# A change to a kernel

A Trainium2 kernel in raw Bass. Each change is traced through the code before it is run; then its result is given, and at the end why.

## The inputs

From the reference program:

~~~python
D_MODEL = 1024
BATCH = 1
SEQ = 2048
DEPTH = 1
DEC_BATCH = 8
DEC_SEQ = 8
PAST_LEN = 4096
PAGE_SIZE = 128
GLA_HEADS = 8
GLA_DK = 32
GLA_DV = 64
GLA_LOW_RANK = 16
GLA_GATE_NORM = 16.0
GLA_CHUNK = 64
SWA_HEADS = 8
SWA_KV_HEADS = 2
SWA_DIM = 64
WINDOW = 128
SWA_BLOCK = 128
MIX_WIDTH = GLA_HEADS * GLA_DV + SWA_HEADS * SWA_DIM
D_FF = -(-8 * D_MODEL // (3 * 256)) * 256
PLE_DIM = 256
EPS = 1e-6
IN_SPLITS = (GLA_HEADS * GLA_DK, GLA_HEADS * GLA_DK, GLA_HEADS * GLA_DV, GLA_HEADS * GLA_DV,
             GLA_LOW_RANK, SWA_HEADS * SWA_DIM, SWA_KV_HEADS * SWA_DIM, SWA_KV_HEADS * SWA_DIM)
D_IN = sum(IN_SPLITS)
kernel_name = "hymba_gla_swa_sink_alibi_decode_step"
_drawn_inputs = setup_inputs
def setup_inputs(seed: int = 0) -> dict:
    key = jax.random.key(seed)
    ks = jax.random.split(key, 24)
    f32 = jnp.float32
    def nrm(k, shape, scale):
        return jax.random.normal(k, shape, f32) * scale
    def gain(k, n):
        return 1.0 + 0.05 * jax.random.normal(k, (DEPTH, n), f32)
    w_buf = min(WINDOW, PAST_LEN)
    return {
        "x_prompt": nrm(ks[0], (BATCH, SEQ, D_MODEL), 1.0),
        "x_sample": nrm(ks[1], (DEC_BATCH, DEC_SEQ, D_MODEL), 1.0),
        "p_prompt": nrm(ks[2], (DEPTH, BATCH, SEQ, PLE_DIM), 1.0),
        "p_sample": nrm(ks[3], (DEPTH, DEC_BATCH, DEC_SEQ, PLE_DIM), 1.0),
        "state_gla": nrm(ks[4], (DEPTH, DEC_BATCH, GLA_HEADS, GLA_DK, GLA_DV), 0.5),
        "cache_swa_k": nrm(ks[5], (DEPTH, DEC_BATCH, w_buf, SWA_KV_HEADS, SWA_DIM), 1.0),
        "cache_swa_v": nrm(ks[6], (DEPTH, DEC_BATCH, w_buf, SWA_KV_HEADS, SWA_DIM), 1.0),
        "w_pre_mix": gain(ks[7], D_MODEL),
        "w_in": nrm(ks[8], (DEPTH, D_MODEL, D_IN), D_MODEL ** -0.5),
        "gla_gate_up": nrm(ks[9], (DEPTH, GLA_LOW_RANK, GLA_HEADS * GLA_DK), GLA_LOW_RANK ** -0.5),
        "gla_gate_b": nrm(ks[10], (DEPTH, GLA_HEADS * GLA_DK), 0.1),
        "gla_norm_w": gain(ks[11], GLA_DV),
        "swa_sinks": nrm(ks[12], (DEPTH, SWA_HEADS), 1.0),
        "w_out": nrm(ks[13], (DEPTH, MIX_WIDTH, D_MODEL), MIX_WIDTH ** -0.5),
        "w_post_mix": gain(ks[14], D_MODEL),
        "w_pre_ffn": gain(ks[15], D_MODEL),
        "w_gate": nrm(ks[16], (DEPTH, D_MODEL, D_FF), D_MODEL ** -0.5),
        "w_up": nrm(ks[17], (DEPTH, D_MODEL, D_FF), D_MODEL ** -0.5),
        "w_down": nrm(ks[18], (DEPTH, D_FF, D_MODEL), D_FF ** -0.5),
        "w_post_ffn": gain(ks[19], D_MODEL),
        "w_ple_gate": nrm(ks[20], (DEPTH, D_MODEL, D_MODEL), D_MODEL ** -0.5),
        "w_ple_proj": nrm(ks[21], (DEPTH, PLE_DIM, D_MODEL), PLE_DIM ** -0.5),
    }
def setup_inputs(seed=0):
    import zlib
    import numpy as np
    out = dict(_drawn_inputs(seed))
    spreads = {}
    factors = {'swa_sinks': 2.744}
    for name, (base, spread) in spreads.items():
        noise = np.random.default_rng([zlib.crc32(name.encode()), seed]).standard_normal(out[name].shape)
        drawn = base * np.exp(spread * noise) if base else spread * noise
        out[name] = __import__('jax').numpy.asarray(drawn.astype(out[name].dtype))
    for name, factor in factors.items():
        out[name] = (out[name] * factor).astype(out[name].dtype)
    return out
~~~

## The kernel

This version passes the check below. Parts that the changes do not touch are left out, as marked.

~~~python
from contextlib import ExitStack
import numpy as np
import concourse.bass as bass
from concourse import mybir
f32 = mybir.dt.float32
f32r = mybir.dt.float32r
u32 = mybir.dt.uint32
ACT = mybir.ActivationFunctionType
ALU = mybir.AluOpType
AX = mybir.AxisListType
P = 128
D_MODEL, SEQ, DEC_BATCH, DEC_SEQ, PLE_DIM, D_FF = 1024, 2048, 8, 8, 256, 2816
HEADS, DK, DV, LOW_RANK, KV_HEADS, SWA_DIM, WINDOW = 8, 32, 64, 16, 2, 64, 128
GATE_NORM, EPS = 16.0, 1e-6
CHUNKS = 4
PT = SEQ // CHUNKS
TILES = PT // P
NT = CHUNKS * TILES
DB = 2
NS = DEC_BATCH // DB
DT = DB * DEC_SEQ
SAMPLE = DEC_BATCH * DEC_SEQ
WIDE = PT + SAMPLE
HW = WIDE // 2
KM = D_MODEL // P
KF = D_FF // P
# ... lines 27 to 33 left out
ZQ, ZK, ZV, ZSQ, ZSK, ZSV, ZG, ZN = 0, 2, 4, 8, 12, 13, 14, 16
# ... lines 35 to 37 left out
def wide(c):
    return c == CHUNKS - 1
def width(c):
    return WIDE if wide(c) else PT
FB = [list(range(f, min(f + 4, KF))) for f in range(0, KF, 4)]
# ... lines 43 to 48 stand in the diff
        out.append(("g", f))
        out.append(("u", f))
# ... lines 51 to 62 left out
FFN = ffn_units()
# ... lines 64 to 66 left out
PLE_ORDER = [("proj", 0)] + [("ple", m) for m in range(4)] + [("proj", 1)] + [("ple", m) for m in range(4, 8)]
# ... lines 68 to 70 left out
OUT_K = [4, 5, 0, 1, 2, 3, 6, 7]
# ... lines 72 to 87 left out
    order = PLE_ORDER if not wide(c) else [("proj", 0), ("proj", 1)] + [("ple", m) for m in range(KM)]
# ... lines 89 to 96 left out
UNITS, FIRST, BOUNDS = [], {}, {}
# ... lines 98 to 102 left out
G0 = [0]
# ... lines 104 to 106 left out
GROUP = {(_u.kind, _u.c, _m) + ((_u.groups[0][1][0][0] // 4,) if _u.kind == "dn" else ()): G0[_n] + _i
         for _n, _u in enumerate(UNITS) for _i, (_m, _) in enumerate(_u.groups)}
def done(n):
    return G0[n + 1]
def phase_done(kind, c):
    return G0[BOUNDS[(kind, c)][1]]
PARTS = [4 if (u.kind, u.c) == ("z", 1) else 2 for u in UNITS]
# ... lines 114 to 137 left out
ADDS = ["M0", "P0", "M1", "P1", "M2", "P2", "M3", "P3"]
BESIDE = [[] for _ in range(NPART + 1)]
def beside(kind, c, i, *step):
    p = part_of(kind, c, i)
    assert p <= NPART
    BESIDE[p].append(step)
def norm_steps(kind, c, name, sq, mean, nm, per=2, sp=None):
# ... lines 145 to 149 left out
    for i in range(0, KM, per):
        ks = list(range(i, i + per))
# ... lines 152 to 154 left out
def tile_steps(kind, c, first, stride, tiles, gap=14):
    last = 0
    for i, t in enumerate(tiles):
        n = 16 if t < NT else 11
        off = gap * min(i, TILES) + 9 * max(0, i - TILES)
        for s in range(n):
            last = first + int((off + s) * stride)
            beside(kind, c, last, "tile", t, s)
    return last
def chunk_tiles(c):
    return list(range(c * TILES, c * TILES + TILES)) + (list(range(NT, NT + NS)) if wide(c) else [])
def head_steps(kind, c, first, of):
    for part in range(2 if wide(of) else 1):
        for s in range(9):
            beside(kind, c, first, "head", of, part, s)
            first += 1
    return first
def gate_steps(kind, c, first, of):
# ... lines 173 to 224 stand in the diff
    beside("ple", 3, 2, "ln", "P3")
    beside("ple", 3, 3, "newt", "P3")
    for i in range(4):
        for s in ("nm", "sp"):
            beside("ple", 3, 3, s, "P3", [2 * i, 2 * i + 1])
# ... lines 230 to 232 left out
        self.sem, self.a, self.b = sem, a, b
# ... lines 234 to 237 left out
def build(nc, A, O):
    ctx = ExitStack()
    with ctx:
        def sb(name, shape, dt=f32):
            return ctx.enter_context(nc.sbuf_tensor(name, shape, dt))
        def sem(name):
            return ctx.enter_context(nc.semaphore(name))
        w_raw = [sb(f"w_raw{s}", [P, KM * P]) for s in range(2)]
        wh = [sb(f"wh{s}", [P, KM * P], f32r) for s in range(2)]
        wl = [sb(f"wl{s}", [P, KM * P], f32r) for s in range(2)]
# ... lines 248 to 259 left out
        bias_dec = sb("bias_dec", [P, P + DT])
        sinks = sb("sinks", [P, HEADS])
        sink_dec = sb("sink_dec", [P, 1])
        ta = sb("ta", [P, WIDE])
        tb = sb("tb", [P, WIDE])
# ... lines 265 to 271 stand in the diff
        vsp = [sb(f"vsp{s}", [P, P]) for s in range(2)]
        kdec = sb("kdec", [P, DB, 2, P + DT])
        vdec = sb("vdec", [P, DB, P])
        vdn = sb("vdn", [P, P])
        ke2 = sb("ke2", [P, DB, 2, DT])
# ... lines 277 to 285 left out
        def put(region, offset, name, shape, dt=f32, over=0):
            n = int(np.prod(shape[1:])) * 4
            assert offset + n <= SZ[region] + over, (name, offset + n, SZ[region])
            return nc.alloc_sbuf_tensor_at(name, shape, dt, offset=start[region] + offset)
        n_, w_ = KM * PT * 4, KM * WIDE * 4
# ... lines 291 to 293 left out
        dh, dl = put("R", 0, "dh", [P, KM, PT], f32r), put("R", n_, "dl", [P, KM, PT], f32r)
        dh3, dl3 = put("R", 0, "dh3", [P, KM, WIDE], f32r), put("R", w_, "dl3", [P, KM, WIDE], f32r)
        gh = put("C", 0, "gh", [P, 4, PT], f32r)
        gl = put("C", 4 * PT * 4, "gl", [P, 4, PT], f32r)
        gh3 = put("R", 0, "gh3", [P, 4, WIDE], f32r)
# ... lines 299 to 304 stand in the diff
        p_raw = put("R", 2 * n_, "p_raw", [P, KP, PT])
        ph = put("R", 2 * n_ + 2 * PT * 4, "ph", [P, KP, PT], f32r)
        pl = put("R", 2 * n_ + 4 * PT * 4, "pl", [P, KP, PT], f32r)
        pjb = put("R", 2 * n_ + 6 * PT * 4, "pjb", [P, 4, PT])
        mixO = put("O", 0, "mixO", [P, KM, WIDE])
# ... lines 310 to 313 left out
        class Scratch:
            def __init__(self):
                self.used = 0
            def __call__(self, name, shape, dt=f32):
                o = self.used
# ... lines 319 to 326 stand in the diff
        qd = [r(f"qd{i}", [P, 2, 4, P // 2]) for i in range(2)]
        A_t = r("A_t", [P, HEADS, P])
# ... lines 329 to 335 left out
        sc_at = r.used
        sc = r("sc", [P, 2, 4, 2, P])
        pt = [sc[:, hf, :, :, :].rearrange("p m g k -> p (m g k)").rearrange("p (g n) -> p g n", g=2)
              for hf in range(2)]
        scd = put("R", sc_at, "scd", [P, P + DT])
# ... lines 341 to 346 stand in the diff
        tj = [h(f"tj{i}", [P, 4, n]) for i, n in enumerate(HP)]
        hsq = [h(f"hsq{i}", [P, 4, n]) for i, n in enumerate(HP)]
        hrs = [h(f"hrs{i}", [P, 4, n]) for i, n in enumerate(HP)]
        hu = [h(f"hu{i}", [P, 4, n]) for i, n in enumerate(HP)]
        ps = ctx.enter_context(nc.psum_tensor("ps", [P, 8, 512], f32))
# ... lines 352 to 354 left out
        hd = [nc.dram_tensor(f"hd{c}", [P, KM, width(c)], f32).ap() for c in range(CHUNKS)]
# ... lines 356 to 361 left out
        def halves(c):
            return [(i, slice(i * HW, i * HW + HW)) for i in range(2)] if wide(c) else [(0, slice(0, PT))]
# ... lines 364 to 370 left out
        def norm_src(name, k):
            kind, c = name[0], int(name[1])
            if kind == "X":
                return x3[:, k, :] if c == 3 else mixF[:, k, :]
            return mF(c, k) if kind == "P" else mixO[:, k, 0:width(c)]
        def x_chunk(t, c, k):
            n = width(c)
            return A[t][:, KM * PT * c + k * n:KM * PT * c + (k + 1) * n]
        def tokens(t):
            return slice((t % TILES) * P, (t % TILES) * P + P) if t < NT else \
                slice(PT + (t - NT) * DT, PT + (t - NT + 1) * DT)
# ... lines 382 to 399 left out
        first_in, consts_in, consts_set = sem("first_in"), sem("consts_in"), sem("consts_set")
        w_in = [sem(f"w_in{s}") for s in range(2)]
        w_hi, w_lod, w_lop = sem("w_hi"), sem("w_lod"), sem("w_lop")
        gd = sem("group_done")
# ... lines 404 to 410 stand in the diff
        zt_in = [sem(f"zt_in{s}") for s in range(2)]
        og_in, p_in, y_out = sem("og_in"), sem("p_in"), sem("y_out")
        kd_in, sv_in, s_out, last_out = sem("kd_in"), sem("sv_in"), sem("s_out"), sem("last_out")
        a_sq, v_ss, t_mean, a_guess, v_newt = sem("a_sq"), sem("v_ss"), sem("t_mean"), sem("a_guess"), sem("v_newt")
        v_nm, v_res, a_hi, a_lo = sem("v_nm"), sem("v_res"), sem("a_hi"), sem("a_lo")
        p_hi, p_lo = sem("p_hi"), sem("p_lo")
        a_sig, a_gh, v_gl = sem("a_sig"), sem("a_gh"), sem("v_gl")
        v_pg, v_y = sem("v_pg"), sem("v_y")
        t_lr, a_lr, t_gate, v_ga, a_ga, v_gf = (sem("t_lr"), sem("a_lr"), sem("t_gate"), sem("v_ga"), sem("a_ga"),
                                               sem("v_gf"))
        h_sq, h_tanh, h_mean, h_guess, h_gg, h_newt, h_o = (sem("h_sq"), sem("h_tanh"), sem("h_mean"), sem("h_guess"),
                                                           sem("h_gg"), sem("h_newt"), sem("h_o"))
# ... lines 423 to 455 left out
        def evicted(g):
            return ev[g % 2], g // 2 + 1
# ... lines 458 to 461 left out
        def split_val(name, k):
            ks = OUT_K if name[0] == "O" else list(range(KM))
            return SPLITS.index(name) * KM + ks.index(k) + 1
        def add_at(name, k):
            return ADDS.index(name) * KM + k + 1
        Z_VAL, val = {}, [0] * 4
        for c in range(CHUNKS):
            for j in range(N_Z):
                before = val[j % 4]
                val[j % 4] += 32 if wide(c) and j < ZG else 16
# ... lines 472 to 478 stand in the diff
        H_O = {c: 4 * (max(i for i, x in enumerate(H_ORD) if x[0] == c) + 1) for c in range(CHUNKS)}
        SPLIT_FREE = {"X0": 0, "X1": 0, "O0": phase_done("z", 1), "X2": phase_done("z", 0), "F0": phase_done("out", 0),
                      "O1": GROUP[("u", 0, KF - 1)] + 1, "P0": phase_done("z", 2), "X3": phase_done("ple", 0),
                      "F1": phase_done("out", 1), "O2": GROUP[("u", 1, KF - 1)] + 1, "P1": phase_done("z", 3),
                      "F2": phase_done("out", 2), "O3": GROUP[("u", 2, KF - 1)] + 1, "P2": phase_done("ple", 1),
# ... lines 484 to 488 left out
        loads = [(head_w[:], A["head_w"]), (ident[:], A["ident"]), (head_mask[:], A["head_mask"]),
# ... lines 490 to 494 left out
        def _(sp):
            def load_weights(n):
                sp.dma_start(w_raw[n % 2][:], A["w"][UNITS[n].w, :, :]).then_inc(w_in[n % 2], 16)
            def load_x(c, k):
                dst = x3[:, k, :] if wide(c) else mixF[:, k, :]
                sp.dma_start(dst, x_chunk("x", c, k)).then_inc(x_in[k], 16)
            def load_tile(t):
                if t == NT:
                    for s in range(4):
                        sp.wait_ge(z_out[s], Z_END[3][s])
                    sp.dma_start(zts[:, :, :], zds).then_inc(zt_in[0], 16)
                    return
# ... lines 507 to 515 stand in the diff
                    sp.dma_start(kw[t % 2][:, :, :], zd[:, ZSK, a * P:(a + 2) * P]
                                 .rearrange("p (h n) -> p h n", h=2)).then_inc(zt_in[t % 2], 16)
# ... lines 518 to 532 stand in the diff
                                 A["cache_kT"][rows(g), s * DB * P:(s + 1) * DB * P]
                                 .rearrange("p (b n) -> p b n", b=DB)).then_inc(kd_in, 16)
            def load_state(s):
                sp.dma_start(vdec[:, :, :], A["cache_vr"][:, s * DB * P:(s + 1) * DB * P]
                             .rearrange("p (b n) -> p b n", b=DB)).then_inc(sv_in, 16)
                for hh in range(4):
                    r_ = slice(DK * hh, DK * hh + DK)
# ... lines 540 to 542 left out
            def evict(n, i):
                u = UNITS[n]
                m, g = u.groups[i][0], G0[n] + i
                if u.kind == "z":
                    src = zst[m % 4]
                    sp.wait_ge(*evicted(g))
                    if m >= ZG:
                        sp.dma_start(ogd[u.c][:, m - ZG, :], src[:, 0:width(u.c)]).then_inc(z_out[m % 4], 16)
                        return
                    sp.dma_start(zd[:, m, u.c * PT:(u.c + 1) * PT], src[:, 0:PT]).then_inc(z_out[m % 4], 16)
                    if wide(u.c):
                        sp.dma_start(zds[:, m, :], src[:, PT:WIDE]).then_inc(z_out[m % 4], 16)
                if u.kind == "ple":
                    sp.wait_ge(v_y, u.c * KM + m + 1)
                    sp.dma_start(x_chunk_out(u.c, m), mF(u.c, m)).then_inc(y_out, 16)
            def x_chunk_out(c, k):
# ... lines 559 to 570 stand in the diff
                    if p_qe.at(t, 0) > 0:
# ... lines 572 to 577 stand in the diff
                        load_keys(0)
                        load_state(0)
                    if s == 15:
                        sp.wait_ge(p_s.sem, p_s.at(t, 2))
                        for hh in range(4):
                            r_ = slice(DK * hh, DK * hh + DK)
                            sp.dma_start(O["state_p"][r_, :, :], S[r_, :, DV * hh:DV * hh + DV]).then_inc(last_out, 16)
                if t >= NT:
# ... lines 586 to 589 left out
                    if s == 10:
                        sp.wait_ge(p_s.sem, p_s.at(t, 2 * DB))
                        for hh in range(4):
                            r_ = slice(DK * hh, DK * hh + DK)
# ... lines 594 to 601 left out
            def step(what, *a):
                if what == "xload":
# ... lines 604 to 610 stand in the diff
                elif what == "tile":
                    tile(*a)
                elif what == "head" and a[2] == 0:
# ... lines 614 to 620 left out
                elif what == "gate" and a[1] in (6, 8):
                    c, s = a
                    q = (s - 6) // 2
                    sp.wait_ge(v_gf, 4 * c + 2 * q + 2)
# ... lines 625 to 640 stand in the diff
                        sp.wait_ge(a_lo, split_val("F3", KM - 1))
                    else:
                        sp.wait_ge(h_o, H_O[c + 1])
                    n, o = width(c), KP * PT * c
                    dst = p_raw3[:, :, :] if wide(c) else p_raw[:, :, :]
                    sp.dma_start(dst, A["p"][:, o:o + KP * n].rearrange("p (k t) -> p k t", k=KP)).then_inc(p_in, 16)
            for dst, src in first_loads:
                sp.dma_start(dst, src).then_inc(first_in, 16)
            load_weights(0)
# ... lines 650 to 657 stand in the diff
            load_weights(2)
            for n in range(NU + 1):
# ... lines 660 to 668 left out
            sp.dma_start(O["kv"][:, :, 0:P], zd[:, ZSK:ZSV + 1, SEQ - P:SEQ]).then_inc(last_out, 16)
            sp.dma_start(O["kv"][:, :, P:P + SAMPLE], zds[:, ZSK:ZSV + 1, :]).then_inc(last_out, 16)
            sp.dma_start(O["k_keep"], A["cache_k"][:, DEC_SEQ:, :]).then_inc(last_out, 16)
            sp.dma_start(O["v_keep"], A["cache_v"][:, DEC_SEQ:, :]).then_inc(last_out, 16)
            sp.wait_ge(last_out, 16 * 8)
            sp.wait_ge(s_out, 64 * NS)
            sp.wait_ge(y_out, 16 * KM * CHUNKS)
        @block.gpsimd
        def _(gp):
# ... lines 678 to 716 left out
            def diagonal(t):
                w = tw(t)
                gp.wait_ge(a_vt.sem, a_vt.at(t, 3))
                if t_o.at(t, 0) > 0:
                    gp.wait_ge(t_o.sem, t_o.at(t, 0))
                TT(A_t[0:w, :, 0:w], ident[0:w, 0:w].rearrange("p (a i) -> p a i", a=1).broadcast_to([w, HEADS, w]),
                   lane(dsb[0:w, :], HEADS).broadcast_to([w, HEADS, w]), ALU.mult).then_inc(p_A.sem, 1)
            def queries(t):
                w = tw(t)
                if t_o.at(t, 0) > 0:
                    gp.wait_ge(t_o.sem, t_o.at(t, 0))
                gp.wait_ge(a_eg.sem, a_eg.at(t, 1))
                TT(qe[:, :, 0:w], zs(t, ZQ, ZQ + 2), eg[:, :, 0:w], ALU.mult).then_inc(p_qe.sem, 1)
            def state(t):
                gp.wait_ge(t_o.sem, t_o.at(t, 1))
                for n, (b, r_) in enumerate(spans(t)):
                    gp.wait_ge(v_um.sem, v_um.at(t, b + 1))
# ... lines 734 to 736 left out
                    gp.wait_ge(p_s.sem, p_s.at(t, 2 * n + 1))
                    TT(s_, s_, (um1 if b else um)[:, :, :], ALU.add).then_inc(p_s.sem, 1)
            def tile(t, s):
# ... lines 740 to 745 stand in the diff
                elif s == 1:
                    products(t)
# ... lines 748 to 763 left out
                    state(t)
            for k in range(KM):
# ... lines 766 to 772 stand in the diff
                        split(n + 1)
                    for s in BESIDE[p]:
# ... lines 775 to 777 left out
        def _(act):
# ... lines 779 to 785 left out
            def split(n):
                act.wait_ge(w_in[n % 2], 16 * (n // 2 + 1))
                if n >= 2:
                    act.wait_ge(gd, done(n - 2))
                A_(wh[n % 2][:], w_raw[n % 2][:], ACT.Copy).then_inc(w_hi, 1)
# ... lines 791 to 1109 left out
        def _(dve):
# ... lines 1111 to 1153 left out
            def add_squares(name, ks):
                n = width(int(name[1]))
                for k in ks:
# ... lines 1157 to 1161 left out
                    V.tensor_tensor(ssq[:, 0:n], ssq[:, 0:n], sq[k % 2][:, 0:n], ALU.add).then_inc(v_ss, 1)
            def newton(name):
# ... lines 1164 to 1172 left out
                V.scalar_tensor_tensor(rs[:, 0:n], u, -3.0, rs[:, 0:n], ALU.add, ALU.mult).then_inc(v_newt, 1)
            def apply(name, ks):
# ... lines 1175 to 1178 left out
                for k in ks:
                    if kind == "F":
                        dve.wait_ge(h_out[k], 16 * (c + 1))
                    src = norm_src(name, k)
                    V.scalar_tensor_tensor(src, src, cols[:, wcol + k:wcol + k + 1], rs[:, 0:n], ALU.mult, ALU.mult
# ... lines 1184 to 1194 stand in the diff
                for k in ks:
                    src = mixO[:, k, 0:width(c)] if kind == "O" else norm_src(name, k)
                    if name == "O3" and k == KM - 2:
                        dve.wait_ge(gd, phase_done("ffn", 2))
                    dve.wait_ge(a_hi, split_val(name, k))
                    V.tensor_tensor(lo[:, k, :], src, hi[:, k, :].bitcast(f32), ALU.subtract).then_inc(a_lo, 1)
            def gate(c, s):
                n = width(c)
# ... lines 1203 to 1208 stand in the diff
                                    ).then_inc(v_ga, 1)
# ... lines 1210 to 1226 left out
            def head(c, part, s):
# ... lines 1228 to 1230 left out
                for jj in range(2):
# ... lines 1232 to 1236 left out
                    elif s == 4:
                        dve.wait_ge(h_guess, 4 * i + 2 + jj + 1)
                        V.tensor_tensor(u_[:, js, :], r_[:, js, :], r_[:, js, :], ALU.mult).then_inc(h_newt, 1)
                    elif s == 5:
                        dve.wait_ge(h_newt, 6 * i + jj + 1)
                        V.scalar_tensor_tensor(u_[:, js, :], head_mean(part, jj), cols[:, C_EPS:C_EPS + 1], u_[:, js, :],
                                               ALU.add, ALU.mult).then_inc(h_newt, 1)
# ... lines 1244 to 1247 left out
                    elif s == 7:
                        dve.wait_ge(h_newt, 6 * i + 4 + jj + 1)
                        dve.wait_ge(h_gg, 2 * i + jj + 1)
                        V.tensor_tensor(r_[:, js, :], r_[:, js, :], t_[:, js, :], ALU.mult).then_inc(h_o, 1)
                    elif s == 8:
                        dve.wait_ge(h_o, 4 * i + jj + 1)
                        V.scalar_tensor_tensor(mix[:, js, :], mix[:, js, :], cols[:, C_HN:C_HN + 1], r_[:, js, :],
                                               ALU.mult, ALU.mult).then_inc(h_o, 1)
# ... lines 1256 to 1261 stand in the diff
            def decay(t, l):
                i, w = level_index(t, l), tw(t)
# ... lines 1264 to 1388 left out
            def step(what, *a):
# ... lines 1390 to 1403 left out
                elif what == "psplit":
                    c, = a
                    dve.wait_ge(p_hi, c + 1)
                    if wide(c):
                        src, hi, lo = p_raw3[:, :, :], ph3[:, :, :], pl3[:, :, :]
                    else:
                        src, hi, lo = p_raw[:, :, :], ph[:, :, :], pl[:, :, :]
                    V.tensor_tensor(lo, src, hi.bitcast(f32), ALU.subtract).then_inc(p_lo, 1)
            for b in zeroed:
                V.memset(b[(slice(None),) * len(b.shape)], 0.0).then_inc(consts_set, 1)
# ... lines 1414 to 1422 left out
            add_squares("X0", range(KM))
            split(0)
# ... lines 1425 to 1431 stand in the diff
                        evict(*e)
                    if n + 1 < NU and p == PART0[n]:
# ... lines 1434 to 1439 left out
        def _(pe):
            MM, TR = nc.tensor.matmul, nc.tensor.transpose
# ... lines 1442 to 1447 left out
            def dense(n, part):
                u = UNITS[n]
                first = n in FIRST.values() or (u.kind == "ple" and UNITS[n - 1].kind == "proj")
                lo_, hi_ = 8 * part // PARTS[n], 8 * (part + 1) // PARTS[n]
                xh, xl = operand(u)
# ... lines 1453 to 1482 stand in the diff
                pe.wait_ge(v_ss, ss_at(name, KM - 2))
                for src, first in ((ssq, True), (sq[(KM - 1) % 2], False)):
                    for hh, r_ in halves(c):
                        out = ps[:, hh, 0:r_.stop - r_.start]
                        last = MM(out, mean_w[:], src[:, r_], start=first, stop=not first)
                last.then_inc(t_mean, 1)
            def gate(c, s):
                if s == 0:
# ... lines 1491 to 1494 left out
                    for k in range(KM):
                        pe.wait_ge(a_lo, split_val(f"X{c}", k))
                        for x, (ww, xx) in enumerate(((lrh, hi), (lrh, lo), (lrl, hi))):
                            for hh, r_ in halves(c):
                                last = MM(ps[0:LOW_RANK, b + hh, 0:r_.stop - r_.start], ww[:, k, :], xx[:, k, r_],
                                          start=(k == 0 and x == 0), stop=(k == KM - 1 and x == 2))
                    last.then_inc(t_lr, 1)
# ... lines 1502 to 1511 left out
            def head(c, part, s):
# ... lines 1513 to 1517 left out
                for j in range(4):
# ... lines 1519 to 1524 left out
                    last = MM(out, head_w[:], hsq[part][:, j, :], start=True, stop=True)
                    if j % 2:
                        last.then_inc(h_mean, 1)
            def level(t, l):
# ... lines 1529 to 1536 left out
                for q in range(2):
                    last = MM(ps[0:w, i % 2, q * 4 * rt:(q + 1) * 4 * rt].rearrange("p (h i) -> p h i", h=4),
                              kd[i % 2][:, q, 0:w], qd[i % 2][:, q, :, 0:rt], start=True, stop=True)
# ... lines 1540 to 1545 stand in the diff
                    if t % TILES == 0:
                        for g in first_groups(t):
                            pe.wait_ge(*evicted(g))
                        if t // TILES == 0:
# ... lines 1550 to 1552 left out
                for m in (2 * rnd, 2 * rnd + 1):
                    for g in range(2):
                        last = MM(score_bank(m, g), zt[t % 2][rows(g), ZSQ + m, :], kw[t % 2][rows(g), :, :],
                                  start=True, stop=True)
                last.then_inc(t_sc.sem, 1)
# ... lines 1558 to 1661 left out
            def sample_tile(t, s):
# ... lines 1663 to 1682 left out
                elif s == 7:
                    pe.wait_ge(a_norm.sem, a_norm.at(t, 1))
                    TR(ps[:, 4, 0:P], scd[:, 0:P], ident[:])
                    TR(ps[0:DT, 4, P:2 * P], scd[:, P:P + DT], ident[:]).then_inc(t_pt.sem, 1)
                elif s == 8:
                    out_gla(t)
                elif s == 9:
                    pe.wait_ge(v_um.sem, v_um.at(t, DB))
                    pe.wait_ge(a_pt.sem, a_pt.at(t, 2))
                    for b in range(DB):
                        out = ps[:, 2, 32 * b:32 * b + 32]
                        for g in range(2):
                            i = 32 * (2 * b + g)
                            MM(out[rows(g), :], vdec[:, b, rows(g)], ptd[:, i:i + 32], start=True, stop=False)
                            last = MM(out[rows(g), :], vdn[0:DT, rows(g)], ptd[0:DT, P + i:P + i + 32], start=False,
                                      stop=True)
                    last.then_inc(t_pv.sem, 1)
            def step(what, *a):
                if what == "mean":
                    mean(*a)
                elif what == "gate":
                    gate(*a)
                elif what == "head":
# ... lines 1706 to 1712 stand in the diff
                for p in range(PART0[n], PART0[n + 1] if n < NU else NPART + 1):
                    if n < NU:
# ... lines 1715 to 1717 left out
def constants():
# ... lines 1719 to 1731 left out
    first = dist.copy()
# ... lines 1733 to 1753 left out
def kernel(**inputs):
# ... lines 1755 to 1758 left out
        F = prompt.shape[-1]
# ... lines 1760 to 1766 left out
    def as_units(w):
        K, M = w.shape
# ... lines 1769 to 1778 left out
    ffn = []
# ... lines 1780 to 1787 left out
    proj = as_units(a["w_ple_proj"][0]).reshape(2, 4, P, PLE_DIM).transpose(0, 2, 1, 3).reshape(2, P, D_MODEL)
    ple = as_units(a["w_ple_gate"][0])
# ... lines 1790 to 1841 left out
~~~

## The check

Each version is built for the chip and then run in the instruction-level simulator with its race detector on. The run must end, and the outputs must be finite and agree with the reference within bounds. A version can fail by a data race, a semaphore race, a deadlock, NaN or inf, wrong values, a read of memory that it has not written, or a refusal by the build. The simulator fills memory that was never written with NaN and refuses most reads of bytes that still belong to an earlier tile. The race detector takes semaphore waits and drains, with what follows from them, as order. Queue order serves between TensorE's matmuls and transposes, except in the row-tile case below; on another engine it does not order a compute instruction's write after an earlier compute instruction's read, whatever the distance. It also counts as data races, when nothing orders them, two engines on one PSUM bank and 32-partition quadrant, reads included; two matmuls from different row tiles of one tiling mode into one bank and quadrant; and two Pool instructions in which different Q7 cores both read or both write the same 16 partitions, the cores being counted from each operand's start partition. A wait on an engine's compute instruction covers its earlier compute instructions. Most reads of SBUF or PSUM bytes last written under another tensor's name are refused, padding included.

## Change 1, to the kernel above

~~~diff
--- before.py
+++ after.py
@@ -43,6 +43,11 @@
 class Unit:
     def __init__(self, kind, c, w, groups):
         self.kind, self.c, self.w, self.groups = kind, c, w, groups
+        n = len(groups[0][1])
+        if kind == "dn" and n == 2:
+            self.order = [(i + a, j) for i in range(0, len(groups), 2) for j in range(n) for a in range(2)]
+        else:
+            self.order = [(i, j) for i in range(len(groups)) for j in range(n)]
 def ffn_units():
     out = []
     def pair(f):
@@ -173,52 +178,67 @@
     for s in range(9):
         beside(kind, c, first + s, "gate", of, s)
 def o_split(c):
-    for i in range(2):
-        beside("out", c, 0, "sp", f"O{c}", OUT_K[4 * i:4 * i + 4])
+    early = 0 if c == 0 else KM - 2 if wide(c) else KM
+    if early:
+        beside("ffn", c - 1, 2 * len(FFN) - 2, "sp", f"O{c}", OUT_K[0:early])
+    if early < KM:
+        beside("out", c, 0, "sp", f"O{c}", OUT_K[early:])
 def schedule():
     beside("z", 0, 0, "xload", 1)
     gate_steps("z", 0, 1, 0)
     norm_steps("z", 0, "X1", 7, 10, 13, sp=True)
     gate_steps("z", 0, 22, 1)
-    t = tile_steps("z", 1, 4, 1, chunk_tiles(0))
+    beside("z", 0, 31, "tload", 0)
+    t = tile_steps("z", 1, 1, 1, chunk_tiles(0))
     beside("z", 1, 30, "xload", 2)
     t = head_steps("z", 1, t + 1, 0)
     o_split(0)
     norm_steps("out", 0, "X2", 1, 4, 8, sp=True)
     gate_steps("z", 2, 1, 2)
+    beside("z", 2, 0, "rload", "M0")
+    beside("z", 2, 31, "tload", TILES)
     norm_steps("z", 2, "M0", 2, 5, 9)
     norm_steps("z", 2, "F0", 14, 17, 20, sp=True)
-    t = tile_steps("ffn", 0, 8, 1.9, chunk_tiles(1))
+    t = tile_steps("ffn", 0, 2, 1.9, chunk_tiles(1))
     t = head_steps("ffn", 0, t + 1, 1)
     beside("ffn", 0, t, "pload", 0)
     beside("ffn", 0, t + 4, "psplit", 0)
     o_split(1)
-    beside("out", 1, 0, "xload", 3)
+    beside("out", 1, 0, "rload", "P0")
     norm_steps("out", 1, "P0", 1, 4, 8, sp=True)
+    beside("ple", 0, 0, "rload", "M1")
+    beside("ple", 0, 2, "xload", 3)
     norm_steps("ple", 0, "M1", 1, 3, 6)
     norm_steps("ple", 0, "X3", 10, 12, 15)
     beside("z", 3, 0, "sp", "X3", list(range(KM)))
     gate_steps("z", 3, 1, 3)
+    beside("z", 3, 31, "tload", 2 * TILES)
     norm_steps("z", 3, "F1", 3, 6, 9, sp=True)
-    t = tile_steps("ffn", 1, 8, 1.9, chunk_tiles(2))
+    t = tile_steps("ffn", 1, 2, 1.9, chunk_tiles(2))
     t = head_steps("ffn", 1, t + 1, 2)
     beside("ffn", 1, t, "pload", 1)
     beside("ffn", 1, t + 4, "psplit", 1)
     o_split(2)
+    beside("out", 2, 0, "rload", "P1")
     norm_steps("out", 2, "P1", 1, 4, 8, sp=True)
+    beside("ple", 1, 0, "rload", "M2")
+    beside("ple", 1, 15, "tload", 3 * TILES)
     norm_steps("ple", 1, "M2", 1, 3, 6)
     norm_steps("ple", 1, "F2", 10, 12, 15, sp=True)
-    t = tile_steps("ffn", 2, 4, 1.1, chunk_tiles(3))
+    t = tile_steps("ffn", 2, 2, 1.1, chunk_tiles(3))
     t = head_steps("ffn", 2, t + 1, 3)
     assert t <= 2 * len(FFN), t
     beside("out", 3, 0, "pload", 2)
+    beside("out", 3, 0, "rload", "P2")
     o_split(3)
     norm_steps("out", 3, "P2", 1, 4, 8, sp=True)
     beside("out", 3, 6, "psplit", 2)
+    beside("ple", 2, 0, "rload", "M3")
     norm_steps("ple", 2, "M3", 1, 3, 6)
     norm_steps("ple", 2, "F3", 10, 12, 15, sp=True)
     beside("ffn", 3, 8, "pload", 3)
     beside("ffn", 3, 12, "psplit", 3)
+    beside("ffn", 3, 2 * len(FFN) - 4, "rload", "P3")
     for ks in (list(range(4)), list(range(4, 8))):
         beside("ple", 3, 0, "sq", "P3", ks)
     beside("ple", 3, 2, "mean", "P3")
@@ -265,7 +285,6 @@
         sq = [sb(f"sq{s}", [P, WIDE]) for s in range(2)]
         ssq = sb("ssq", [P, WIDE])
         rs = sb("rs", [P, WIDE])
-        xs = [sb(f"xs{s}", [P, WIDE]) for s in range(3)]
         S = sb("S", [P, 2, 4 * DV])
         Sd = sb("Sd", [P, DB, 2, 4 * DV])
         kw = [sb(f"kw{s}", [P, 2, P]) for s in range(2)]
@@ -299,6 +318,8 @@
         gl3 = put("R", 4 * WIDE * 4, "gl3", [P, 4, WIDE], f32r)
         mixF3 = put("R", w_, "mixF3", [P, KM, WIDE])
         x3 = put("C", 0, "x3", [P, KM, WIDE])
+        res_m = put("B", 0, "res_m", [P, KM, WIDE])
+        res_p = put("C", 0, "res_p", [P, KM, WIDE])
         zst = [put("C", i * WIDE * 4, f"zst{i}", [P, WIDE]) for i in range(4)]
         ga = [put("C", (4 + 2 * q) * WIDE * 4, f"ga{q}", [P, WIDE]) for q in range(2)]
         gb = [put("C", (5 + 2 * q) * WIDE * 4, f"gb{q}", [P, WIDE]) for q in range(2)]
@@ -319,8 +340,8 @@
                 self.used += -(-int(np.prod(shape[1:])) * 4 // 32) * 32
                 return put("R", o, name, shape, dt)
         r = Scratch()
-        zt = [r(f"zt{s}", [P, ZN, P]) for s in range(2)]
-        zts = put("R", 0, "zts", [P, ZN, SAMPLE])
+        zt = [put("R", 2 * w_ + s * ZN * P * 4, f"zt{s}", [P, ZN, P]) for s in range(2)]
+        zts = put("R", 2 * w_, "zts", [P, ZN, SAMPLE])
         qm = r("qm", [P, 2, 4, P])
         e_lev = [r(f"e_lev{i}", [P, 2, P]) for i in range(3)]
         kd = [r(f"kd{i}", [P, 2, P]) for i in range(2)]
@@ -341,6 +362,7 @@
         ptd = put("R", sc_at + 1024, "ptd", [P, 2 * P])
         um1 = put("R", sc_at + 2048, "um1", [P, 2, 4 * DV])
         ktok2 = put("R", sc_at + 4096, "ktok2", [P, DB, 2 * P])
+        assert r.used <= 2 * w_
         h = Scratch()
         HP = [PT, SAMPLE]
         og = [h(f"og{i}", [P, 4, n]) for i, n in enumerate(HP)]
@@ -404,7 +426,7 @@
         ev = [sem(f"evicted{s}") for s in range(2)]
         x_first = [sem(f"x_first{k}") for k in range(KM)]
         x_in = [sem(f"x_in{k}") for k in range(KM)]
-        xs_in = [sem(f"xs_in{s}") for s in range(3)]
+        r_in = [sem(f"r_in{k}") for k in range(KM)]
         h_out = [sem(f"h_out{k}") for k in range(KM)]
         z_out = [sem(f"z_out{s}") for s in range(4)]
         g_out = [sem(f"g_out{q}") for q in range(2)]
@@ -472,7 +494,11 @@
                 Z_VAL[(c, j)] = (before, val[j % 4])
         Z_END = {c: [max(Z_VAL[(c, j)][1] for j in range(N_Z) if j % 4 == s) for s in range(4)]
                  for c in range(CHUNKS)}
+        Z_MID = {c: [max(Z_VAL[(c, j)][1] for j in range(ZG) if j % 4 == s) for s in range(4)]
+                 for c in range(CHUNKS)}
         G_VAL = {c: 16 * (c + 1) + (16 if wide(c) else 0) for c in range(CHUNKS)}
+        def region_free(t):
+            return phase_done(*{0: ("z", 0), 1: ("z", 2), 2: ("z", 3), 3: ("ple", 1)}[t // TILES])
         def zt_val(t):
             return 32 * (t // 2 + 1) if t < NT else 32 * (NT // 2) + 16
         H_ORD = [(c, part) for c in range(CHUNKS) for part in range(2 if wide(c) else 1)]
@@ -507,9 +533,11 @@
                 c = t // TILES
                 if t % TILES == 0:
                     for s in range(4):
-                        sp.wait_ge(z_out[s], Z_END[c][s])
+                        sp.wait_ge(z_out[s], Z_MID[c][s])
                     for q in range(2):
                         sp.wait_ge(g_out[q], G_VAL[c])
+                    if t == 3 * TILES:
+                        sp.wait_ge(gd, GROUP[("proj", 1, KM - 1)] + 1)
                 sp.dma_start(zt[t % 2][:, :, :], zd[:, :, t * P:(t + 1) * P]).then_inc(zt_in[t % 2], 16)
                 a = max(t - 1, 0)
                 if t:
@@ -518,15 +546,22 @@
                 else:
                     sp.dma_start(kw[0][:, :, :], zd[:, ZSK:ZSK + 1, 0:P].broadcast_to([P, 2, P])
                                  ).then_inc(zt_in[0], 16)
-            def load_residual(j):
-                name, k = ADDS[j // KM], j % KM
+            def load_residual(name):
                 c = int(name[1])
-                if j >= 3:
-                    sp.wait_ge(v_res, j - 2)
-                if name[0] == "P":
-                    sp.wait_ge(h_out[k], 16 * (c + 1))
-                src = hd[c][:, k, :] if name[0] == "P" else x_chunk("x", c, k)
-                sp.dma_start(xs[j % 3][:, 0:width(c)], src).then_inc(xs_in[j % 3], 16)
+                if name[0] == "M":
+                    sp.wait_ge(gd, phase_done("out", c))
+                elif wide(c):
+                    sp.wait_ge(gd, GROUP[("u", c, KF - 1)] + 1)
+                else:
+                    sp.wait_ge(gd, phase_done("ffn", c))
+                for k in range(KM):
+                    if name[0] == "P":
+                        sp.wait_ge(h_out[k], 16 * (c + 1))
+                        src = hd[c][:, k, :]
+                    else:
+                        src = x_chunk("x", c, k)
+                    dst = res_p if name[0] == "P" else res_m
+                    sp.dma_start(dst[:, k, 0:width(c)], src).then_inc(r_in[k], 16)
             def load_keys(s):
                 for g in range(2):
                     sp.dma_start(kdec[rows(g), :, g, 0:P],
@@ -559,12 +594,6 @@
                 n = width(c)
                 return O["y"][:, KM * PT * c + k * n:KM * PT * c + (k + 1) * n]
             def tile(t, s):
-                if t < NT and s == 0 and t % TILES == 0:
-                    before = {0: ("z", 0), 1: ("z", 2), 2: ("z", 3), 3: ("ple", 1)}[t // TILES]
-                    sp.wait_ge(gd, phase_done(*before))
-                    if t >= 2 * TILES:
-                        sp.wait_ge(v_pg, KM * (t // TILES - 1))
-                    load_tile(t)
                 if t < NT and s == 3 and (t % TILES < TILES - 1 or t == NT - 1):
                     if v_lev.at(t, 0) > 0:
                         sp.wait_ge(v_lev.sem, v_lev.at(t, 0))
@@ -572,6 +601,8 @@
                         sp.wait_ge(p_qe.sem, p_qe.at(t, 0))
                     if t_sc.at(t, 0) > 0:
                         sp.wait_ge(t_sc.sem, t_sc.at(t, 0))
+                    if t in (2 * TILES, 3 * TILES):
+                        sp.wait_ge(v_pg, KM * (t // TILES - 1))
                     load_tile(t + 1)
                 if t == NT - 1:
                     if s == 4:
@@ -604,7 +635,7 @@
                     c, = a
                     for k in range(KM):
                         if wide(c):
-                            sp.wait_ge(gd, phase_done("ffn", 0))
+                            sp.wait_ge(v_res, add_at("P0", k))
                         else:
                             sp.wait_ge(a_lo, split_val(f"X{c - 1}", k))
                         load_x(c, k)
@@ -625,16 +656,16 @@
                     sp.dma_start(zd[:, ZG + q, c * PT:(c + 1) * PT], ga[q][:, 0:PT]).then_inc(g_out[q], 16)
                     if wide(c):
                         sp.dma_start(zds[:, ZG + q, :], ga[q][:, PT:WIDE]).then_inc(g_out[q], 16)
-                elif what == "nm" and a[0][0] in "MP":
+                elif what == "nm" and a[0][0] == "M":
                     name, ks = a
                     c = int(name[1])
                     for k in ks:
-                        if name[0] == "M":
-                            sp.wait_ge(v_res, add_at(name, k))
-                            sp.dma_start(hd[c][:, k, :], mixO[:, k, 0:width(c)]).then_inc(h_out[k], 16)
-                        j = ADDS.index(name) * KM + k + 3
-                        if j < KM * len(ADDS):
-                            load_residual(j)
+                        sp.wait_ge(v_res, add_at(name, k))
+                        sp.dma_start(hd[c][:, k, :], mixO[:, k, 0:width(c)]).then_inc(h_out[k], 16)
+                elif what == "rload":
+                    load_residual(*a)
+                elif what == "tload":
+                    load_tile(*a)
                 elif what == "pload":
                     c, = a
                     if wide(c):
@@ -650,8 +681,6 @@
             load_weights(1)
             for dst, src in loads:
                 sp.dma_start(dst, src).then_inc(consts_in, 16)
-            for j in range(3):
-                load_residual(j)
             sp.wait_ge(consts_set, N_SET)
             sp.wait_ge(w_lod, 1)
             sp.wait_ge(w_lop, 1)
@@ -740,6 +769,9 @@
                 sample = t >= NT
                 if s == 0:
                     z_there(t)
+                    if t < NT and t % TILES == 0:
+                        gp.wait_ge(gd, region_free(t))
+                        gp.wait_ge(consts_in, 16 * len(loads))
                     diff(t, 0)
                     diff(t, 1)
                     ends(t)
@@ -766,7 +798,6 @@
                 gp.dma_start(mixF[:, k, :], x_chunk("x", 0, k)).then_inc(x_first[k], 16)
             gp.wait_ge(consts_set, N_SET)
             split(0)
-            gp.wait_ge(consts_in, 16 * len(loads))
             for n in range(NU + 1):
                 for p in range(PART0[n], PART0[n + 1] if n < NU else NPART + 1):
                     if n + 1 < NU and p == PART0[n]:
@@ -1184,11 +1215,11 @@
                                            ).then_inc(v_nm, 1)
                 if kind in "MP":
                     for k in ks:
-                        j = ADDS.index(name) * KM + k
                         src = norm_src(name, k)
-                        dve.wait_ge(xs_in[j % 3], 16 * (j // 3 + 1))
+                        dve.wait_ge(r_in[k], 16 * (ADDS.index(name) + 1))
                         dve.wait_ge(v_nm, i * KM + k + 1)
-                        V.tensor_tensor(src, src, xs[j % 3][:, 0:n], ALU.add).then_inc(v_res, 1)
+                        V.tensor_tensor(src, src, (res_m if kind == "M" else res_p)[:, k, 0:n], ALU.add
+                                        ).then_inc(v_res, 1)
             def small(name, ks):
                 kind, c = name[0], int(name[1])
                 hi, lo = split_at(name)
@@ -1203,6 +1234,8 @@
                 def pre(q):
                     dve.wait_ge(t_gate, 2 * c + q + 1)
                     b = 2 if wide(c) else 6 - 2 * q
+                    if c == 0 and q == 0:
+                        dve.wait_ge(consts_in, 16 * len(loads))
                     if c:
                         dve.wait_ge(g_out[q], G_VAL[c - 1])
                     V.tensor_scalar(flat(ga[q][:, 0:n], c), banks(b, c), cols[:, C_GB + q:C_GB + q + 1], None, ALU.add
@@ -1256,6 +1289,8 @@
             def masked_queries(t):
                 w = tw(t)
                 dve.wait_ge(zt_in[t % 2 if t < NT else 0], zt_val(min(t, NT)))
+                if t < NT and t % TILES == 0:
+                    dve.wait_ge(gd, region_free(t))
                 for q in range(2):
                     V.tensor_tensor(qm[:, q, :, 0:w], zs(t, ZQ + q, ZQ + q + 1).broadcast_to([P, 4, w]),
                                     lane(head_mask[:, :], 4).broadcast_to([P, 4, w]), ALU.mult).then_inc(v_qm.sem, 1)
@@ -1425,7 +1460,6 @@
             newton("X0")
             apply("X0", range(KM))
             small("X0", range(KM))
-            dve.wait_ge(consts_in, 16 * len(loads))
             for n in range(NU + 1):
                 for p in range(PART0[n], PART0[n + 1] if n < NU else NPART + 1):
                     for e in EVICT[p]:
@@ -1453,30 +1487,28 @@
                 if part == 0:
                     pe.wait_ge(w_lod, n + 1)
                     pe.wait_ge(w_lop, n + 1)
-                b = 0
-                for i, (m, ks) in enumerate(u.groups):
-                    g = G0[n] + i
-                    for j, (k, blk) in enumerate(ks):
-                        if lo_ <= b < hi_:
-                            if j == 0:
-                                if g >= 2:
-                                    pe.wait_ge(*evicted(g - 2))
-                                if u.kind == "proj" and i == 0:
-                                    pe.wait_ge(p_lo, u.c + 1)
-                            if first and u.kind in ("z", "out", "g", "ple"):
-                                pe.wait_ge(a_lo, split_val({"z": "X", "out": "O", "g": "F", "ple": "P"}[u.kind] + str(u.c), k))
-                            if u.kind == "dn" and i == 0:
-                                pe.wait_ge(v_gl, u.c * KF + k + 1)
-                            kk = k % 4 if u.kind == "dn" else k
-                            w_ = slice(blk * P, blk * P + P)
-                            for x, (ww, xx) in enumerate(((wh, xh), (wh, xl), (wl, xh))):
-                                for hh, r_ in halves(u.c):
-                                    out = ps[:, 4 + 2 * (g % 2) + hh, 0:HW] if wide(u.c) else ps[:, 5 + 2 * (g % 2), :]
-                                    last = MM(out, ww[n % 2][:, w_], xx[:, kk, r_], start=(j == 0 and x == 0),
-                                              stop=(j == len(ks) - 1 and x == 2))
-                            if j == len(ks) - 1:
-                                last.then_inc(gd, 1)
-                        b += 1
+                for b in range(lo_, hi_):
+                    i, j = u.order[b]
+                    m, ks = u.groups[i]
+                    (k, blk), g = ks[j], G0[n] + i
+                    if j == 0:
+                        if g >= 2:
+                            pe.wait_ge(*evicted(g - 2))
+                        if u.kind == "proj" and i == 0:
+                            pe.wait_ge(p_lo, u.c + 1)
+                    if first and u.kind in ("z", "out", "g", "ple"):
+                        pe.wait_ge(a_lo, split_val({"z": "X", "out": "O", "g": "F", "ple": "P"}[u.kind] + str(u.c), k))
+                    if u.kind == "dn" and i == 0:
+                        pe.wait_ge(v_gl, u.c * KF + k + 1)
+                    kk = k % 4 if u.kind == "dn" else k
+                    w_ = slice(blk * P, blk * P + P)
+                    for x, (ww, xx) in enumerate(((wh, xh), (wh, xl), (wl, xh))):
+                        for hh, r_ in halves(u.c):
+                            out = ps[:, 4 + 2 * (g % 2) + hh, 0:HW] if wide(u.c) else ps[:, 5 + 2 * (g % 2), :]
+                            last = MM(out, ww[n % 2][:, w_], xx[:, kk, r_], start=(j == 0 and x == 0),
+                                      stop=(j == len(ks) - 1 and x == 2))
+                    if j == len(ks) - 1:
+                        last.then_inc(gd, 1)
             def mean(name):
                 c = int(name[1])
                 pe.wait_ge(a_sq, sq_at(name, KM - 1))
@@ -1540,6 +1572,8 @@
                 last.then_inc(t_lev.sem, 1)
             def prompt_scores(t, rnd):
                 if rnd == 0:
+                    if t == 0:
+                        pe.wait_ge(consts_in, 16 * len(loads))
                     pe.wait_ge(zt_in[t % 2], zt_val(t))
                     if a_pt.at(t, 0) > 0:
                         pe.wait_ge(a_pt.sem, a_pt.at(t, 0))
@@ -1706,7 +1740,6 @@
                     head(*a)
                 elif what == "tile":
                     (prompt_tile if a[0] < NT else sample_tile)(*a)
-            pe.wait_ge(consts_in, 16 * len(loads))
             pe.wait_ge(consts_set, N_SET)
             mean("X0")
             for n in range(NU + 1):
~~~

### Trace

1. The hunks, in order.
   - `Unit` gains `order`; two-k `dn` units interleave pairs of groups (PSUM banks by `g % 2`).
   - `schedule` and `o_split`: O1 and O2 are split at the end of the preceding ffn, and O3 in part. Explicit `rload` and `tload` steps appear, and the tiles start earlier.
   - The three `xs` buffers go. `res_m` (region B, offset 0) and `res_p` (region C, offset 0), each [P, 8, 576], replace them.
   - `zt` and `zts` move to R offset `2 * w_`, with `assert r.used <= 2 * w_`.
   - `xs_in[3]` becomes `r_in[8]`. `Z_MID` and `region_free` are new.
   - SP: `load_tile` waits `Z_MID`; `load_residual` takes a name; the wait block at tile s == 0 goes, and `v_pg` moves to s == 3. `xload 3` waits `v_res`.
   - Pool and DVE gain `region_free` waits at first tiles. The `consts_in` waits move to first uses.
   - PE `dense` loops over `u.order`.

2. `order`. A two-k `dn` unit has 8 blocks and 4 groups: (0,0),(1,0),(0,1),(1,1),(2,0)... Part 0 covers blocks 0 to 3, which are groups 0 and 1 whole. Do two open groups share a bank? Narrow chunks use `5 + 2 * (g % 2)`, banks 5 and 7; the wide chunk uses 4,5 and 6,7. Each group keeps its own bank and its own `start`. `gd` still rises in group order. `v_gl` at i == 0 is waited for both k values before any later group uses them. Closed.

3. `zt` in R. `n_` = 16384 and `w_` = 18432, so `2 * w_` = 36864. Each `zt` is 16*128*4 = 8192 bytes, ending at 53248. `pjb` already ends at 32768 + 12288 + 8192 = 53248, so the region is large enough. `zt0` (36864 to 45056) lies on `ph` and `pl`, and `zt1` lies exactly on `pjb`. Part of `r` is left out, so the `r.used` sum cannot be formed.

4. Can `tload 8` overwrite `ph`/`pl` of chunk 0 while PE reads them? It stands at ("z", 3, 31). By then SP has waited `evicted(g)` for z 3 groups, which PE computes after ple 0. Tile 9 goes into `zt1` over `pjb`, behind `v_pg` >= 8, the count for chunk 0. For t = 12, SP waits `GROUP[("proj", 1, KM - 1)] + 1`, and tile 13 waits `v_pg` >= 16. Closed.

5. `Z_MID`. Slot `m % 4` of `z_out` rises again for the og columns, m >= 14. Could an og increment meet the `Z_MID` wait early? `Z_VAL` keeps a `before` value for reuse of `zst[m % 4]`, but the line that uses it is left out. `g_out` is ordered visibly: `pre(q)` waits `G_VAL[c - 1]` before rewriting `ga`. The og load of `head` at s == 0 is also left out, so its own wait cannot be seen. Nothing failing is printed here.

6. `r_in[k]`. Adds come in the order M0, P0, M1, ..., waits are 16 to 128, and the rloads stand in the same order. P loads also wait `h_out[k]`, which follows the M add that consumed the previous increment. `xload 3` writes `x3[:, k]` over `res_p[:, k]` and waits `v_res` at P0's k, so that overwrite is closed.

7. `res_m` in B waits `phase_done("out", c)`, the end of PE's reads of O there. The F split that reuses B follows the M add on DVE, through the norm of F. No failure is printed.

8. `res_p` in C: who else holds C? `gh` has bytes 0 to 8192, `gl` 8192 to 16384, and `x3`, `zst`, `ga` and `gb` are there too. `res_p` writes k at 2304*k for 2048 bytes when narrow, so it covers nearly all of `gh`/`gl`. For P0 and P1, `phase_done("ffn", c)` frees `gh`/`gl`. The next ACT write of `gh` follows DVE's add through `a_lo` of F and then `gd`. Those two close.

9. P2 is loaded at ("out", 3, 0), behind `phase_done("ffn", 2)` and `h_out`. Is anything else live in C during out 3? The DVE split has an untouched line: `if name == "O3" and k == KM - 2: dve.wait_ge(gd, phase_done("ffn", 2))`. O3 as a whole is already free at `GROUP[("u", 2, KF - 1)] + 1`, which ends PE's reads of F2. What PE still reads between that point and the end of ffn 2 is `gh` and `gl`, for the `dn` units. So `lo[:, 6]` and `lo[:, 7]` of O3 land on `gh`/`gl`, in C.

10. The sizes agree. A wide hi/lo pair takes 2*18432 = 36864 bytes; a narrow pair takes 32768. `put` has an `over` argument for running past a region. A wide lo at `w_` has k = 6 at 18432 + 6*2304 = 32256 to 34560 and k = 7 up to 36864. If B is 32768 bytes with C next, those rows spill into C bytes 0 to 4096. The lines placing them are left out, but the diff repeats the fact twice: O3's early split stops at `KM - 2`, and P3's load into `res_p` waits for the last `u` of chunk 3, the last reader of F3, although ffn 3 keeps `gh3`/`gl3` in R.

11. Follow out 3. After `gd` reaches `phase_done("ffn", 2)`, DVE writes O3 `lo` for k = 6 and 7. PE reads both in every out unit, 8 units in all. At the same `gd` value SP issues `dst[:, k, 0:width(c)]` for P2: k = 0 to bytes 0 to 2048 of C, and k = 1 to 2304 to 4352. Is there a wait between them? `load_residual` for c = 2 takes the `else` branch, which waits only ffn 2, then `h_out[k]` >= 48, which comes from M2's store. Neither follows DVE's O3 write or PE's out 3 reads. P2's add belongs to out 3 parts 8 onward, so the DMA is not held back either. The old code put P2 in `xs`, clear of C.

12. Remaining: `consts_in`. PE waits at `t == 0`, Pool at the first tile, DVE at gate 0; ACT is unchanged. `norm_steps` needs of `cols` cannot be fully followed, as `first_loads` is left out. The `tload` at ("z", 0, 31) stands after unit 13 has finished at part 27 and after gate 1 at part 30, so no stall is visible.

13. Weighing. The P2 residual DMA into `res_p` and O3's lo rows 6 and 7 share bytes in C with no order between DMA and DVE write, or DMA and PE reads. This holds on every schedule. A read of those bytes under the other name, or wrong sums, would follow from the same overlap, but the unordered accesses are met first. The forecast is a data race; the remaining doubt is the hidden placement of the wide pair.

Verdict before the run: it fails with a data race (chance of passing: 14 in 100).

### Result

The version failed with a data race.

~~~text
RaceCondition: Single-core race (core 0)
WRITE(res_p_64) without proper synchronization with prior op READ(bl3_52) which is PE instruction #9427, but this WRITE is only synchronized with PE instructions through #9388. The current op is SDMA packets on HWDGE queue of SP (qSPDynamicHW) engines 0,1,2,3,4,5,6,7,8,9,10,11,12,13,14,15 (#621 on engine 0).
Prior Instruction I-24354 :  PE Matmult out=[dt.float32@ps_set+2048:[[4096, 128], [1, 288]]] in=[dt.float32r@bl3_52_set+3456:[[4608, 128], [1, 288]], dt.float32r@wh0_set+768:[[1024, 128], [1, 128]]] start_tensor_calc=False stop_tensor_calc=False tile_size=(128, 128) tile_position=(0, 0) 
Current Instruction I-1634 :  SP DMACopy wait:S[h_out0]>=48 out=[dt.float32@res_p_64_set:[[4608, 128], [1, 512]]] in=[dt.float32@hd2_set:[[4096, 128], [1, 512]]] queue=qSPDynamicHW mode=Copy oob_is_err=True cce_op=AluOpType.bypass single_packet=False ant_dge_precooked=True  update:S[r_in0]+=16
~~~

## Trying a fix

Steps 9 to 11 found this fault: `res_p` row 0 takes P2 from `hd2` behind `h_out0` >= 48, while PE #9427 reads `bl3` row 6 (3456 = 6 * 576). Waiting for out 3 would likely block evictions, so rows 0 and 1 need bytes outside C; the space of `xs` serves.

~~~diff
--- before.py
+++ after.py
@@ -286,4 +286,5 @@
         ssq = sb("ssq", [P, WIDE])
         rs = sb("rs", [P, WIDE])
+        res_x = sb("res_x", [P, 2, PT])
         S = sb("S", [P, 2, 4 * DV])
         Sd = sb("Sd", [P, DB, 2, 4 * DV])
@@ -391,4 +392,8 @@
         def mF(c, k):
             return mixF3[:, k, :] if wide(c) else mixF[:, k, :]
+        def res_row(name, k):
+            if name == "P2" and k < 2:
+                return res_x[:, k, :]
+            return (res_m if name[0] == "M" else res_p)[:, k, 0:width(int(name[1]))]
         def norm_src(name, k):
             kind, c = name[0], int(name[1])
@@ -561,6 +566,5 @@
                     else:
                         src = x_chunk("x", c, k)
-                    dst = res_p if name[0] == "P" else res_m
-                    sp.dma_start(dst[:, k, 0:width(c)], src).then_inc(r_in[k], 16)
+                    sp.dma_start(res_row(name, k), src).then_inc(r_in[k], 16)
             def load_keys(s):
                 for g in range(2):
@@ -1219,6 +1223,5 @@
                         dve.wait_ge(r_in[k], 16 * (ADDS.index(name) + 1))
                         dve.wait_ge(v_nm, i * KM + k + 1)
-                        V.tensor_tensor(src, src, (res_m if kind == "M" else res_p)[:, k, 0:n], ALU.add
-                                        ).then_inc(v_res, 1)
+                        V.tensor_tensor(src, src, res_row(name, k), ALU.add).then_inc(v_res, 1)
             def small(name, ks):
                 kind, c = name[0], int(name[1])
~~~

P2 rows 0 and 1 now use 4096 bytes of their own, less than the 6912 that `xs` held. Row 2 starts at byte 4608 of C, past the likely 4096-byte spill of `bl3`, and no wait or count changes, so no new deadlock arises. The placement of C is hidden, and a later reuse of `res_m`, `res_p` or the moved `zt` may hold a second fault that this one concealed. Chance of passing: 72 in 100.

The patched version passed the check.

The pass bears out that the overlap of P2's rows 0 and 1 with the last rows of `bl3` was the whole fault that the check could see. The message names only one pair of accesses in it, row 0 against row 6 of `bl3`. The patched version was not run on a chip. The patch cures the overlap by giving P2's rows 0 and 1 bytes of their own, with no added wait. It gives up 4096 of the 6912 bytes freed with `xs`. That a wait on out 3 would block evictions was not tested, and the printed `evict` of SP does not bear it out, since it issues nothing for an out unit. What such a wait at ("out", 3, 0) could hold back is SP's loading of the weights for the later out units, whose place in its loop is left out.

## Why change 1 failed

The deciding rule comes from the check: a DMA write over bytes whose earlier contents another engine still reads has to be ordered after that read, by semaphore waits or drains and what follows from them. The waits of `load_residual` end before out 3's reads. The old kernel needed no such wait, because P2 went through `xs`, outside C.

A chip could go wrong too (not run): the Trainium skill's architecture page says engines synchronise only through semaphores, so PE could multiply residual data.

The trace in hindsight. Step 11 decided it, on the sizes of step 10 and the DVE line quoted in step 9. Step 10's size of region B was inferred, since its lines are left out; the message settles that the two tensors share bytes, though not the exact size of B. Step 11's "parts 8 onward" rested on the body of `norm_steps`, left out. The patched version keeps the interleaved `dn` order, `Z_MID` and the moved `consts_in` waits, so the question of step 2, which the trace had closed, and the doubts of steps 5 and 12 close for the checker. The sum of `r.used` that step 3 could not form keeps within its assert, since the version was built.

To carry over. When a prefetch buffer is laid over a shared region, add up the largest neighbour that may spill into it, here the wide chunk's split, and look for an order, direct or through another engine, that puts the prefetch after that neighbour's last reader. Where there is none, keep the overlapping rows elsewhere, as the patch does, or add one.
